# A change to a kernel

A Trainium2 kernel in Tile. Each change is traced through the code before it is run; then its result is given, and at the end why.

## The inputs

From the reference program:

~~~python
D_MODEL = 1024
BATCH = 1
SEQ = 512
DEPTH = 2
HEAD_DIM = 64
N_MIX_HEADS = 4
GROUP_W = N_MIX_HEADS * HEAD_DIM
MIX_W = 4 * GROUP_W
ROPE_THETA = 10000.0
EPS = 1e-6
Q_BLOCK = 128
NEG = -1e30
BIG = 1e9
DIL_PATTERNS = ((128, 1), (512, 4), (2048, 16))
MLA_Q_RANK = 256
MLA_KV_RANK = 128
MLA_NOPE = 64
MLA_ROPE = 32
MLA_V = 64
NSA_KV_DIM = 64
NSA_CMP_LEN = 32
NSA_CMP_STRIDE = 16
NSA_CMP_HID = 256
NSA_SEL_LEN = 64
NSA_N_SEL = 16
NSA_WINDOW = 512
SEL_Q_BLOCK = 64
IN_WIDTHS = (
    GROUP_W, GROUP_W, GROUP_W, GROUP_W,
    MLA_Q_RANK, MLA_KV_RANK, MLA_ROPE, GROUP_W,
    GROUP_W, NSA_KV_DIM, NSA_KV_DIM, NSA_KV_DIM, NSA_KV_DIM,
    NSA_KV_DIM, NSA_KV_DIM, 3 * N_MIX_HEADS, GROUP_W,
    GROUP_W, GROUP_W, GROUP_W, GROUP_W,
)
D_IN = sum(IN_WIDTHS)
kernel_name = "hybrid_parallel_heads_dilated_mla_nsa_stickbreak"
_drawn_inputs = setup_inputs
def setup_inputs(seed: int = 0) -> dict:
    key = jax.random.key(seed)
    ks = jax.random.split(key, 16)
    nrm = lambda k, shape, fan: jax.random.normal(k, shape, jnp.float32) * fan ** -0.5
    gain = lambda k, n: 1.0 + 0.05 * jax.random.normal(k, (DEPTH, n), jnp.float32)
    return {
        "x": jax.random.normal(ks[0], (BATCH, SEQ, D_MODEL), jnp.float32),
        "positions": jnp.broadcast_to(jnp.arange(SEQ, dtype=jnp.int32), (BATCH, SEQ)),
        "w_in": nrm(ks[1], (DEPTH, D_MODEL, D_IN), D_MODEL),
        "w_out": nrm(ks[2], (DEPTH, MIX_W, D_MODEL), MIX_W),
        "g_pre": gain(ks[3], D_MODEL),
        "g_post": gain(ks[4], D_MODEL),
        "mla_g_q": gain(ks[5], MLA_Q_RANK),
        "mla_g_kv": gain(ks[6], MLA_KV_RANK),
        "mla_w_uq": nrm(ks[7], (DEPTH, MLA_Q_RANK, N_MIX_HEADS * (MLA_NOPE + MLA_ROPE)), MLA_Q_RANK),
        "mla_w_ukv": nrm(ks[8], (DEPTH, MLA_KV_RANK, N_MIX_HEADS * (MLA_NOPE + MLA_V)), MLA_KV_RANK),
        "nsa_pos_k": 0.5 * jax.random.normal(ks[9], (DEPTH, NSA_CMP_LEN, NSA_KV_DIM), jnp.float32),
        "nsa_pos_v": 0.5 * jax.random.normal(ks[10], (DEPTH, NSA_CMP_LEN, NSA_KV_DIM), jnp.float32),
        "nsa_k_w1": nrm(ks[11], (DEPTH, NSA_CMP_LEN * NSA_KV_DIM, NSA_CMP_HID), NSA_CMP_LEN * NSA_KV_DIM),
        "nsa_k_w2": nrm(ks[12], (DEPTH, NSA_CMP_HID, NSA_KV_DIM), NSA_CMP_HID),
        "nsa_v_w1": nrm(ks[13], (DEPTH, NSA_CMP_LEN * NSA_KV_DIM, NSA_CMP_HID), NSA_CMP_LEN * NSA_KV_DIM),
        "nsa_v_w2": nrm(ks[14], (DEPTH, NSA_CMP_HID, NSA_KV_DIM), NSA_CMP_HID),
    }
def setup_inputs(seed=0):
    import zlib
    import numpy as np
    out = dict(_drawn_inputs(seed))
    spreads = {}
    factors = {'mla_g_q': 5.169, 'mla_g_kv': 3.126, 'nsa_pos_k': 4.842}
    for name, (base, spread) in spreads.items():
        noise = np.random.default_rng([zlib.crc32(name.encode()), seed]).standard_normal(out[name].shape)
        drawn = base * np.exp(spread * noise) if base else spread * noise
        out[name] = jnp.asarray(drawn.astype(out[name].dtype))
    for name, factor in factors.items():
        out[name] = (out[name] * factor).astype(out[name].dtype)
    return out
~~~

## The kernel

This version passes the check below. Parts that the changes do not touch are left out, as marked.

~~~python
import math
import numpy as np
import concourse.bass as bass
import concourse.bacc as bacc
import concourse.tile as tile
from concourse import mybir
from concourse.bass_utils import run_bass_kernel_spmd
F32 = mybir.dt.float32
F32R = mybir.dt.float32r
I32 = mybir.dt.int32
AF = mybir.ActivationFunctionType
OP = mybir.AluOpType
D = 1024
S = 512
L = 2
NB = 4
EPS = 1e-6
NEG = -1e30
SET_EXP_LN = "natural_log_exp_and_others"
O_AQ, O_AK, O_AV, O_AG = 0, 256, 512, 768
O_CQL, O_CKV, O_KR, O_BG = 1024, 1280, 1408, 1440
O_CQ, O_KC, O_VC, O_KS, O_VS, O_KW, O_VW, O_GL, O_CG = (
    1696, 1952, 2016, 2080, 2144, 2208, 2272, 2336, 2348)
O_DQ, O_DK, O_DV, O_DG = 2604, 2860, 3116, 3372
def _r(a, n):
    return list(range(a, a + n))
def _halves(base):
    x1 = [base + 64 * h + j for h in range(4) for j in range(32)]
    x2 = [base + 64 * h + 32 + j for h in range(4) for j in range(32)]
    return x1, x2
def in_chunks():
    c = {}
    c["cq0"], c["cq1"], c["ckv"] = _r(O_CQL, 128), _r(O_CQL + 128, 128), _r(O_CKV, 128)
    c["K1"] = _r(O_KC, 32) + _r(O_KS, 32) + _r(O_KW, 32) + _r(O_KR, 16) + _r(O_GL, 12) + [-1] * 4
    c["K2"] = _r(O_KC + 32, 32) + _r(O_KS + 32, 32) + _r(O_KW + 32, 32) + _r(O_KR + 16, 16) + [-1] * 16
    c["vsw"] = _r(O_VS, 64) + _r(O_VW, 64)
    c["vc"] = _r(O_VC, 64) + [-1] * 64
    for m, base in (("A", O_AG), ("B", O_BG), ("C", O_CG), ("D", O_DG)):
        c["g" + m + "0"], c["g" + m + "1"] = _r(base, 128), _r(base + 128, 128)
    for m, base in (("Aq", O_AQ), ("Ak", O_AK), ("Cq", O_CQ)):
        c[m + "0"], c[m + "1"] = _halves(base)
    for m, base in (("Av", O_AV), ("Dq", O_DQ), ("Dk", O_DK), ("Dv", O_DV)):
        c[m + "0"], c[m + "1"] = _r(base, 128), _r(base + 128, 128)
    return c
IN_ORDER = ["cq0", "cq1", "ckv", "K1", "K2", "vsw", "vc", "gB0", "gB1",
            "Dq0", "Dk0", "Dv0", "Dq1", "Dk1", "Dv1", "gD0", "gD1",
            "Cq0", "Cq1", "gC0", "gC1",
            "Aq0", "Aq1", "Ak0", "Ak1", "Av0", "Av1", "gA0", "gA1"]
IN_IDX = {n: i for i, n in enumerate(IN_ORDER)}
def uq_cols():
    c = []
    for p in range(2):
        c += _r(192 * p, 64) + _r(192 * p + 96, 64)
    for j in range(2):
        for h in range(4):
            c += _r(96 * h + 64 + 16 * j, 16)
    return c
def ukv_cols():
    c = []
    for h in range(4):
        c += _r(128 * h, 64)
    for h in range(4):
        c += _r(128 * h + 64, 64)
    return c
C_ID, C_COL, C_MA, C_CAUS, C_CMP, C_SEL = 0, 128, 136, 648, 1164, 1292
NCONST = 1324
SM_GQ, SM_GKV, SM_PK, SM_PV, SM_W2K, SM_W2V = 0, 2, 3, 19, 35, 291
NSMALL = 419
def const_array():
    c = np.zeros((128, NCONST), np.float32)
    p = np.arange(128)[:, None]
    c[:, C_ID:C_ID + 128] = np.eye(128, dtype=np.float32)
    d = p - np.arange(516)[None, :] + 384
    n = (d <= 128).astype(int) + (d % 4 == 0) + (d % 16 == 0)
    w = np.where((d >= 0) & (n > 0), 8.0 * np.log(np.maximum(n, 1)), NEG)
    c[:, C_MA:C_MA + 512] = w[:, :512]
    c[:, C_CAUS:C_CAUS + 516] = np.where(d >= 0, 0.0, NEG)
    blk = np.arange(32)[None, :]
    for i in range(NB):
        ok = (blk * 16 + 31 <= 128 * i + p) & (blk < 31)
        c[:, C_CMP + 32 * i:C_CMP + 32 * i + 32] = np.where(ok, 0.0, NEG)
    inv32 = (np.float32(10000.0) ** (-np.arange(32, dtype=np.float32) / np.float32(32))).astype(np.float32)
    inv16 = (np.float32(10000.0) ** (-np.arange(16, dtype=np.float32) / np.float32(16))).astype(np.float32)
    pp = np.arange(128)
    c[:, C_COL] = np.where(pp < 64, inv32[pp % 32], inv16[pp % 16])
    cos = (pp < 32) | ((pp >= 64) & (pp < 80))
    c[:, C_COL + 1] = np.where(cos, 0.25, 0.0)
    c[:, C_COL + 2] = np.where(cos, np.float32(0.5 * math.pi), 0.0)
    c[:, C_COL + 4] = 1.0
    c[0:64, C_SEL:C_SEL + 32] = (pp[0:64, None] % 32 == blk) | (pp[0:64, None] % 32 == 31)
    return c
class Arena:
    def __init__(self, ap, n):
        self.ap, self.n = ap, n
        self.freed = {i: i - n for i in range(n)}
        self.clock = 0
        self.low = n
    def get(self, k=1, soft=False):
        best = None
        pairs = sum(i in self.freed and i + 1 in self.freed for i in range(0, self.n - 1, 2))
        for i in range(0, self.n - k + 1, 1 if k == 1 else 2):
            if all(i + j in self.freed for j in range(k)):
                cost = max(self.freed[i + j] for j in range(k))
                if k == 1 and i ^ 1 in self.freed and pairs <= PAIRS:
                    cost += 1 << 20
                if best is None or cost < best[0]:
                    best = (cost, i)
        if best is None:
            if soft:
                return None
            raise RuntimeError(f"arena is full: {k} of {len(self.freed)} free / {self.n}")
        for j in range(k):
            del self.freed[best[1] + j]
        self.low = min(self.low, len(self.freed))
        return Slot(self, best[1], k)
class Slot:
    def __init__(self, arena, i, k):
        self.arena, self.i, self.k = arena, i, k
        self.ap = arena.ap[:, i * 512:(i + k) * 512]
    def free(self):
        self.arena.clock += 1
        for j in range(self.k):
            self.arena.freed[self.i + j] = self.arena.clock
    def halves(self):
        n = self.k // 2
        return [Slot(self.arena, self.i + n * j, n) for j in range(2)]
    def __getitem__(self, key):
        return self.ap[key]
    def v(self, a):
        return self.ap.rearrange("p (a b) -> p a b", a=a)
NR, NF, NRAW = 72, 23, 4
NSTAT = 360
RING = 12
SOON = 50
MAIN = 50
START = (0, 'c', 1, 'g', 'w', 'w', 'w', 2, 3, 'w')
PRE = 2
WARM = 32
HEAD = 'apvvaaavaavavavvaaaaaaaaavvaavvaavaaaaaaaaaaaaaaavvavvavvaaaaaaavaaavaaaaaavaavaavavvaaavaaaaa'
EARLY = 1000
PAIRS = 1
CFILL = ['uq', 'gB0', 'k0', 'k1', 'k2', 'gB1', 'ukv', 'vsw', 'k3', 'Cq0', 'Cq1', 'vc', 'v0', 'gC0', 'v1', 'v2', 'gC1', 'v3']
LAG = 3
CAT = 3
RATIO = (([4.9, 4.9, 4.9, 4.9], [1.44, 1.44, 1.44, 1.44], [1.23, 1.23, 1.23, 1.23, 1.23, 1.23, 1.23, 1.23], [1.661, 2.16, 1.54, 0.578]), ([5.194, 3.636, 5.194, 5.194], [1.228, 1.228, 1.719, 2.001], [0.927, 0.99, 1.116, 1.107, 0.842, 1.386, 1.429, 1.429], [0.729, 0.992, 0.721, 0.347]))
class Build:
    def __init__(self, nc, tc, aps, pools):
        self.nc, self.tc, self.aps = nc, tc, aps
        sb, ps, dr = pools
        self.R = Arena(sb.tile([128, NR * 512], F32R, name="arena_r"), NR)
        self.F = Arena(sb.tile([128, NF * 512], F32, name="arena_f"), NF)
        self.raw = [sb.tile([128, 1024], F32, name=f"raw{i}") for i in range(NRAW)]
        self.glt = [sb.tile([128, 48], F32, name=f"gl{i}") for i in range(2)]
        self.c = sb.tile([128, NCONST], F32, name="consts")
        self.ones = sb.tile([128, 128], F32R, name="ones")
        self.tab = sb.tile([128, 4, 512], F32, name="tab")
        self.st = sb.tile([128, NSTAT + 1], F32, name="stats")
        self.nst = 0
        self.bank = [ps.tile([128, 512], F32, name=f"bank{i}") for i in range(8)]
        self.idle = {"p": [0, 1, 2], "s": [3, 4], "t": [5, 6], "o": [7]}
        self.owner = {i: t for t, v in self.idle.items() for i in v}
        self.since = [0] * 8
        self.tick = 0
        self.wide = ("p", "s", "t")
        self.xs = dr.tile([S, D], F32, name="xs")
        self.ident = self.c[:, C_ID:C_ID + 128]
        self.items, self.nraw, self.nsplit, self.ntake = [], 0, 0, 0
        self.ring, self.cap = 0, RING
        self.nlo = 0
    def ps(self, *tags):
        i = min((i for t in tags for i in self.idle[t]), key=lambda i: self.since[i])
        self.idle[self.owner[i]].remove(i)
        return self.bank[i]
    def psfree(self, *banks):
        for b in banks:
            i = next(i for i, x in enumerate(self.bank) if x is b)
            assert i not in self.idle[self.owner[i]]
            self.idle[self.owner[i]].append(i)
            self.tick += 1
            self.since[i] = self.tick
    def ahead(self, gen, ratios):
        n = 0
        while True:
            self.ratio = ratios[min(n // 10, len(ratios) - 1)]
            n += 1
            with self.tc.high_priority(offset=MAIN):
                c = next(gen, None)
            if c is None:
                return
            yield c
    def soon(self):
        return self.tc.high_priority(offset=SOON)
    def col(self, n=1):
        if self.nst + n > NSTAT:
            self.nst = 0
        a = self.st[:, self.nst:self.nst + n]
        self.nst += n
        return a
    def cc(self, i):
        return self.c[:, C_COL + i:C_COL + i + 1]
    def plan(self):
        for l in range(L):
            for n in self.order():
                self.items.append([l, n, None])
    def order(self):
        o = ["Dq0", "Dk0", "Dv0", "Dv1", "Dq1", "Dk1", "gD0", "gD1"]
        o += ["cq0", "cq1", "ckv", "K1", "K2"] + CFILL
        o += ["Aq0", "Aq1", "Ak0", "Ak1", "Av0", "Av1", "gA0", "gA1"]
        return o + [f"o{i}" for i in (2, 3, 6, 7, 4, 5, 0, 1)]
    def source(self, l, n):
# ... lines 211 to 219 left out
        if n[0] in "kv":
            i = int(n[1])
            return a["w1" + n[0]][l, 512 * i:512 * i + 512].rearrange("(c p) h -> p c h", p=128), 1024
        i = int(n[1])
        return a["w_out"][l, 128 * i:128 * i + 128], 1024
    def load(self, l, n):
        src, w = self.source(l, n)
        dst = self.raw[self.nraw % NRAW][:, :w]
        if len(src.shape) == 3:
            dst = dst.rearrange("p (c h) -> p c h", c=src.shape[1])
        self.nc.sync.dma_start(dst, src)
        self.nraw += 1
    def split(self, l, n, must):
        nc = self.nc
        w = 512 if n in ("ukv", "vc") else 768 if n == "uq" else 1024
        need = 2 if w == 512 else 4
        if not must and self.ring + need > self.cap:
            return False
        raw = self.raw[self.nsplit % NRAW][:, :w]
        pair = n == "vc" or (n[0] in "kv" and n[1:].isdigit())
        k = 2 if pair else need // 2
        got = []
        for _ in range(need // k):
            h = self.R.get(k, soft=not must)
            if h is None:
                self.free(*got)
                return False
            got.append(h)
        if pair:
            c = 8 if n == "vc" else 2
            for j, h in enumerate(got):
                hv = h.ap.rearrange("p (c t h) -> p c t h", c=c, t=2)
                rv = raw[:, 512 * j:512 * j + 512].rearrange("p (c h) -> p c h", c=c)
                nc.scalar.copy(hv[:, :, 0, :], rv)
                nc.gpsimd.tensor_tensor(hv[:, :, 1, :], rv, hv[:, :, 0, :].bitcast(F32), OP.subtract)
        else:
            h, lo = got
            e = HEAD[self.nsplit]
            if e == "a":
                nc.scalar.copy(h[:, :w], raw)
            else:
                (nc.vector if e == "v" else nc.gpsimd).tensor_copy(h[:, :w], raw)
            for a in range(0, w, 512):
                q = slice(a, min(a + 512, w))
                nc.gpsimd.tensor_tensor(lo[:, q], raw[:, q], h[:, q].bitcast(F32), OP.subtract)
        self.items[self.nsplit][2] = got
        self.ring += need
        self.nsplit += 1
        return True
    def pump(self):
        while True:
            while self.nraw < len(self.items) and self.nraw < self.nsplit + NRAW:
                self.load(*self.items[self.nraw][:2])
            if self.nsplit >= len(self.items):
                return
            if not self.split(*self.items[self.nsplit][:2], self.nsplit <= self.ntake):
                return
    def take(self, l, n):
        it = self.items[self.ntake]
        assert it[0] == l and it[1] == n, (it[:2], l, n)
        self.pump()
        self.ntake += 1
        return it[2]
    def done(self, it):
        for s in it:
            self.ring -= s.k
            s.free()
        self.pump()
    def setup(self):
        nc = self.nc
        nc.scalar.preload_act_table_set(SET_EXP_LN)
        self.eps = self.st[:, NSTAT:]
        nc.vector.memset(self.ones.bitcast(F32), 1.0)
        nc.vector.memset(self.eps, EPS)
        self.zero = self.cc(5)
# ... lines 295 to 324 left out
    def rstd(self, ss, n):
        nc = self.nc
        r = self.col()
        nc.scalar.activation(r, ss, AF.Ln, bias=self.eps, scale=1.0 / n)
        nc.scalar.activation(r, r, AF.Exp, scale=-0.5)
        return r
    def new_h(self):
        self.nh = []
        for _ in range(2):
            q = [self.R.get(4, soft=True) for _ in range(2)]
            self.nh.append([t for s in q for t in (s.halves() if s else [self.R.get(2) for _ in range(2)])])
    def h(self, j, k):
        return self.hT[j][k // 2].v(2)[:, k % 2]
# ... lines 338 to 361 left out
    def load_gain(self, name, l):
        g = self.F.get(2)
        a = self.aps[name]
        self.nc.sync.dma_start(g.ap, bass.AP(tensor=a.tensor, offset=a.offset + l * D, ap=[[0, 128], [1, D]]))
        return g
    def mm3(self, out, wh, wl, xh, xl, start, stop):
        mm = self.nc.tensor.matmul
        mm(out, wh, xh, start=start, stop=False, skip_group_check=True)
        mm(out, wh, xl, start=False, stop=False, skip_group_check=True)
        mm(out, wl, xh, start=False, stop=stop, skip_group_check=True)
    def passes(self, out, it, q, ks):
        mm = self.nc.tensor.matmul
        wh, wl = it[0].v(8), it[1].v(8)
        for k in ks:
            if k < 8:
                mm(out[:, q], wh[:, k, :], self.h(0, k)[:, q], start=k == 0, stop=False, skip_group_check=True)
                mm(out[:, q], wh[:, k, :], self.h(1, k)[:, q], start=False, stop=False, skip_group_check=True)
            else:
                mm(out[:, q], wl[:, k - 8, :], self.h(0, k - 8)[:, q], start=False, stop=k == 15, skip_group_check=True)
    def chunk(self, l, n):
        it = self.take(l, n)
        out = self.ps(*self.wide)
        for ks in ((0, 1, 2), (3, 4, 5), (6, 7, 8, 9), range(10, 16)):
            self.passes(out, it, slice(0, S), ks)
            yield 1300
        self.done(it)
        self.out = out
    def value_passes(self, outs, it, j, b):
        wh, wl = it[0].v(4), it[1].v(4)
        out = outs[b // 2][:, 256 * (b % 2):256 * (b % 2) + 256]
        q = slice(128 * b, 128 * b + 128)
        for k in range(4):
            self.mm3(out, self.h(0, 4 * j + k)[:, q], self.h(1, 4 * j + k)[:, q], wh[:, k], wl[:, k],
                     j == 0 and k == 0 and b % 2 == 0, j == 1 and k == 3)
    def value_out(self, outs):
        vs = [self.R.get(2) for _ in range(2)]
        with self.soon():
            for p, out in enumerate(outs):
                ov = out.rearrange("p (b h c) -> p b h c", b=2, h=4)
                for j, v in enumerate(vs):
                    self.value_parts(v.ap.rearrange("p (e b t c) -> p t b e c", e=2, b=4, t=2)[:, :, 2 * p:2 * p + 2],
                                     ov[:, :, 2 * j:2 * j + 2])
                self.psfree(out)
        return vs
    def value_chunk(self, l, m):
        outs = [self.ps(*self.wide) for _ in range(2)]
        for j in range(2):
            it = self.take(l, f"{m}v{j}")
            for b in range(NB):
                self.value_passes(outs, it, j, b)
                yield 1300
            self.done(it)
        self.vs = self.value_out(outs)
    def chunks(self, l):
        its = [self.take(l, n) for n in ("Dq0", "Dk0", "Dv0", "Dv1")]
        outs = self.pre + [self.ps(*self.wide) for n in its[len(self.pre):]]
        self.pre, self.wide = [], ("p", "s", "t")
# ... lines 419 to 427 left out
        return outs
    def split2(self, src, rows=128, pool=True):
        nc = self.nc
        d = self.R.get(2)
        nc.scalar.copy(d[:rows, 0:512], src)
        e = nc.gpsimd if pool else nc.vector
        e.tensor_tensor(d[:rows, 512:1024], src, d[:rows, 0:512].bitcast(F32), OP.subtract)
        return d
    def dma(self, out, in_):
        if out.dtype == F32R:
            out = out.bitcast(F32)
        if in_.dtype == F32R:
            in_ = in_.bitcast(F32)
        self.nc.sync.dma_start(out, in_)
    def rope(self, p1, p2, cos, sin, rows=128, keep=None):
        nc = self.nc
        x1, x2, t1, t2 = (self.F.get() for _ in range(4))
# ... lines 445 to 460 left out
    def gate(self, l, m, i):
        yield from self.chunk(l, f"g{m}{i}")
        self.gate_out(m, i, self.out)
    def gate_out(self, m, i, out):
        if i == 0:
            self.g[m] = self.F.get(2)
        t, e = self.g[m][:, i * 512:i * 512 + 512], self.F.get()
        with self.soon():
            self.nc.vector.tensor_copy(t, out)
        self.psfree(out)
        self.sigmoid(e.ap, t)
        self.nc.gpsimd.tensor_tensor(t, t, e.ap, OP.mult)
        e.free()
        self.have.add(f"g{m}{i}")
    def sigmoid(self, out, x):
        nc = self.nc
        nc.scalar.activation(out, x, AF.Exp, scale=-1.0)
        nc.scalar.activation(out, out, AF.Ln, bias=1.0)
        nc.scalar.activation(out, out, AF.Exp, scale=-1.0)
    def values(self, out):
        nc = self.nc
        v = self.F.get()
        with self.soon():
            nc.scalar.copy(v.ap, out)
            self.psfree(out)
            t = self.ps(*self.wide)
            for b in range(NB):
                nc.tensor.transpose(t[:, b * 128:b * 128 + 128], v[:, b * 128:b * 128 + 128], self.ident)
            d = self.R.get(2)
            self.value_parts(d.ap.rearrange("p (e b t c) -> p t b e c", e=2, b=4, t=2),
                             t.rearrange("p (b e c) -> p b e c", b=4, e=2))
            self.psfree(t)
        v.free()
        return d
    def value_parts(self, d, src):
        self.nc.scalar.copy(d[:, 0], src)
        self.nc.vector.tensor_tensor(d[:, 1], src, d[:, 0].bitcast(F32), OP.subtract)
# ... lines 498 to 510 left out
    def key_stack(self, p1, p2, s=None):
        s = s or self.R.get(2)
        for j, p in enumerate((p1, p2)):
            self.dma(s[32 * j:32 * j + 32], p)
            self.dma(s[64 + 32 * j:96 + 32 * j], p)
        return s
    def parts(self, r1, r2, rows=128):
        p = self.split2(r1[:rows], rows), self.split2(r2[:rows], rows)
        r1.free()
        r2.free()
        return p
    def free(self, *xs):
        for x in xs:
            x.free()
    def load_small(self, l):
        self.sm = self.F.get()
        self.small = self.sm.ap
        self.nc.sync.dma_start(self.small[:, :NSMALL], self.aps["small"][l])
    def proj_b(self, l):
# ... lines 530 to 572 left out
        def logits(x1):
            t = self.ps(*self.wide)
            for b in range(NB):
                nc.tensor.transpose(t[:, b * 32:b * 32 + 32], x1[96:128, b * 128:b * 128 + 128],
                                    self.c[96:128, C_ID + 96:C_ID + 128])
            self.gl = self.glt[l % 2][:, :]
            self.sigmoid(self.gl.rearrange("p (b j) -> p b j", b=4),
                         t[:, 0:128].rearrange("p (b j) -> p b j", b=4)[:, :, 16:28])
            self.psfree(t)
# ... lines 582 to 584 left out
        K = []
# ... lines 586 to 599 left out
        Q = [self.R.get(2) for _ in range(4)]
# ... lines 601 to 634 left out
        V = [self.R.get(2) for _ in range(2)]
# ... lines 636 to 657 left out
    def evac96(self, out, d):
        nc = self.nc
        with self.soon():
            for j in range(2):
                s = out[64 * j:64 * j + 64]
                nc.scalar.copy(d[j][0:64, 0], s)
                nc.vector.tensor_tensor(d[j][0:64, 1], s, d[j][0:64, 0].bitcast(F32), OP.subtract)
        self.psfree(out)
    def d_query(self, p, out):
        nc = self.nc
        with self.soon():
            for j in range(2):
                s, x = self.R.get(), out[64 * j:64 * j + 64]
                nc.scalar.copy(s[0:64], x)
                nc.vector.tensor_tensor(s[64:128], x, s[0:64].bitcast(F32), OP.subtract)
                self.Dq[2 * p + j] = s
        self.psfree(out)
# ... lines 675 to 687 left out
    def proj_d(self, l, p):
        yield from self.chunk(l, f"Dq{p}")
        self.d_query(p, self.out)
        yield from self.chunk(l, f"Dk{p}")
        self.d_key(p, self.out)
        self.have.add(f"D{p}")
    def proj_cq(self, l):
        yield from self.chunk(l, "Cq0")
        a = self.out
        yield from self.chunk(l, "Cq1")
        p = self.parts(*self.rope(a, self.out, self.tab[:, 0], self.tab[:, 1]))
        self.Cq = self.stacks(p, "q")
        self.free(*p)
        self.have.add("Cq")
    def proj_cv(self, l):
        yield from self.chunk(l, "vsw")
        self.cv = self.values(self.out)
        self.have.add("cv")
# ... lines 706 to 756 left out
    def weave(self, owners):
        while self.ntake < len(self.items):
            g = owners.get(self.items[self.ntake][1])
            if g is None:
                return
            while True:
                c = next(g, -1.0)
                if c < 0:
                    break
                yield c
# ... lines 767 to 794 left out
        wide = lambda x: x.rearrange("p (k n) -> p k n", k=2).unsqueeze(2).to_broadcast([128, 2, n, 32])
# ... lines 796 to 842 left out
    def scores_pair(self, out, br, br2, h):
        k, d = self.ck[br], 512 * (self.ck[br2].i - self.ck[br].i)
        o = out.rearrange("p (b n) -> p b n", b=2)
        for j in range(2):
            x = k[:, 512 * j:512 * j + 128]
            x = bass.AP(tensor=x.tensor, offset=x.offset, ap=[x.ap[0], [d, 2], [1, 128]])
            self.nc.tensor.matmul(o, self.Cq[h][:, 0:128], x, start=j == 0, stop=j == 1, skip_group_check=True)
    def val(self, m, br, h, kb):
        if m == "B":
            v, e = self.B[2][h // 2], h % 2
        elif m == "C":
            v, e = self.cv, br
        else:
            v, e = (self.Av if m == "A" else self.Dv)[h // 2], h % 2
        a = 512 * e + 128 * kb
        return v[:, a:a + 128], v[:, a:a + 64]
# ... lines 859 to 932 left out
        nc.scalar.activation(x.ap, s, AF.Copy, scale=0.125)
# ... lines 934 to 956 left out
    def turn(self, blocks):
        nc = self.nc
        t = self.ps("t")
        for j, b in enumerate(blocks):
            nc.tensor.transpose(t[:, 128 * j:128 * j + 128], b, self.ident)
        w = 128 * len(blocks)
        hi, lo = self.R.get(), self.R.get()
        nc.scalar.copy(hi[:, :w], t[:, :w])
        nc.vector.tensor_tensor(lo[:, :w], t[:, :w], hi[:, :w].bitcast(F32), OP.subtract)
        self.psfree(t)
        return hi, lo
    def pv(self, jobs, first, last):
        mm = self.nc.tensor.matmul
        hi = [(o, v[0], x[0]) for o, v, x in jobs]
        lo = [(o[0:64], v[1], x[1]) for o, v, x in reversed(jobs)]
        for n, (o, v, x) in enumerate(hi + lo):
            mm(o, v, x, start=first and n == 0, stop=last and n == 2 * len(jobs) - 1, skip_group_check=True)
# ... lines 974 to 992 left out
    TURNS = (((0, 0), (1, 0), (2, 0), (3, 0)), ((1, 1), (2, 1), (3, 1), (3, 3)), ((2, 2), (3, 2)))
    def attention(self, m, units):
        steps, tiles, left = [], {}, {}
        turns, pend = [], []
        st = {"o": None, "c": None}
        def soft(segs):
            uh = [((br, h), i) for br, h, i in segs]
            if m == "D":
                t = self.stick([(h, i) for _, h, i in segs])
            else:
                t = self.softmax(m, segs)
            a = 0
            for u, i in uh:
                tiles[u, i] = (t, a)
                a += 128 * (i + 1)
            left[t] = sum(i + 1 for _, _, i in segs)
        def drop(t):
            left[t] -= 1
            if left[t] == 0:
                t.free()
# ... lines 1013 to 1065 left out
        def wants():
            u, k, first, last = pend[0][:4]
            if m == "C":
                yield "cmpv" if k == "c" else "cv"
            if last:
                yield f"g{m}{u[1] // 2}"
        for kind, what, after in steps:
            if kind == "c":
                yield "cmpk"
                st["c"] = self.cmp_soft()
                yield 2100
            else:
                soft(what)
                yield 500
            for _ in range(2 if len(turns) > 3 else 1):
                if turns:
                    s2()
                    yield 430
                    if len(pend) > 1:
                        yield from wants()
                        s3()
                        yield 430
            turns += after
        while turns or pend:
            if turns:
                s2()
                yield 430
            if len(pend) > 1 or not turns:
                yield from wants()
                s3()
                yield 430
    def attention_a(self):
        steps = [([(h, 0) for h in range(4)], []), ([(0, 1), (1, 1)], [(0, 0, 0), (0, 1, 0)]),
                 ([(2, 1), (3, 1)], [(0, 2, 0), (0, 3, 0)])]
        for h in range(4):
            steps += [([(h, 2)], []), ([(h, 3)], [(1, h, 0), (1, h, 1)])]
        tiles, left, turns, pend = {}, {}, [], []
        st = {}
        blocks = {(0, 0): ((0, 0), (1, 0), (1, 1)), (1, 0): ((2, 0), (3, 0), (2, 1), (3, 1)),
                  (1, 1): ((2, 2), (3, 2), (3, 3))}
        def s2():
            e, h, k = turns.pop(0)
            bl = blocks[e, k]
            pend.append((e, h, k, self.turn([tiles[h, i][0][:, tiles[h, i][1] + 128 * kb:tiles[h, i][1] + 128 * kb + 128]
                                             for i, kb in bl])))
            for i, _ in bl:
                t = tiles[h, i][0]
                left[t] -= 1
                if left[t] == 0:
                    t.free()
        def s3():
            e, h, k, pt = pend.pop(0)
            first, last = k == 0, k == e
            if h % 2 == 0 and first:
                st["o"] = self.ps("o")
            o, c = st["o"], 256 * (h % 2)
            jobs, a = [], 0
            for kb in {(0, 0): (0, 1), (1, 0): (0, 1), (1, 1): (2, 3)}[e, k]:
                w = 128 if kb == 2 * e + 1 else 256
                jobs.append((o[:, c + 256 - w:c + 256], self.val("A", 0, h, kb), [x[:, a:a + w] for x in pt]))
                a += w
            self.pv(jobs, first, last)
            self.free(*pt)
            if last and h % 2:
                self.gated("A", o, h // 2, e)
                if h == 3:
                    self.ready += [2 * e, 2 * e + 1]
        def some():
            while len(pend) > (LAG if "gA1" not in self.have else 1) or (pend and not turns and not steps):
                yield "gA1"
                s3()
                yield 430
        while steps or turns:
            after = []
            if steps:
                segs, after = steps.pop(0)
                t = self.softmax("A", [(0, h, i) for h, i in segs])
                a = 0
                for h, i in segs:
                    tiles[h, i] = (t, a)
                    a += 128 * (i + 1)
                left[t] = sum(i + 1 for _, i in segs)
                yield 500
            if turns:
                s2()
                yield 430
                yield from some()
            turns += after
    def out_proj(self, l, b, w, gpost, gpre):
        nc = self.nc
        xr = self.F.get(2)
        src = self.aps["x"] if l == 0 else self.xs
        nc.sync.dma_start(xr.ap, src[128 * b:128 * b + 128])
        mh, ml = self.R.get(2), self.R.get(2)
        for mi, m in enumerate("ABCD"):
            v = self.g[m].v(2)[:, :, 128 * b:128 * b + 128]
            q = slice(2 * mi, 2 * mi + 2)
            nc.scalar.copy(mh.v(8)[:, q], v)
            nc.gpsimd.tensor_tensor(ml.v(8)[:, q], v, mh.v(8)[:, q].bitcast(F32), OP.subtract)
        y = [self.ps(*self.wide), self.ps(*self.wide)]
        last = len(self.ready) == NB and b == self.ready[-1]
        t, junk = self.F.get(2), self.F.get()
        ss = self.col(2)
        cs = (2, 3, 6, 7, 4, 5, 0, 1)
        steps = [(c, half) for half in range(2) for c in cs] if last else [(c, half) for c in cs for half in range(2)]
        for c, half in steps:
            if c not in w:
                w[c] = self.take(l, f"o{c}")
            q = slice(512 * half, 512 * half + 512)
            self.mm3(y[half], mh.v(8)[:, c], ml.v(8)[:, c], w[c][0][:, q], w[c][1][:, q], c == cs[0], c == cs[-1])
            if last and half:
                self.cap = RING
                self.done(w.pop(c))
            if c == cs[-1]:
                with self.soon():
# ... lines 1181 to 1184 left out
        self.free(mh, ml, junk)
        dst = (self.aps["y"] if l == L - 1 else self.xs)[128 * b:128 * b + 128]
        with self.soon():
            nc.vector.tensor_tensor(ss[:, 0:1], ss[:, 0:1], ss[:, 1:2], OP.add)
            r = self.rstd(ss[:, 0:1], D)
            for half in range(2):
                q = slice(512 * half, 512 * half + 512)
                nc.vector.scalar_tensor_tensor(t[:, q], t[:, q], r, xr[:, q], op0=OP.mult, op1=OP.add)
                if last or half:
                    a = 512 * half if last else 0
                    nc.sync.dma_start(dst[:, a:512 * half + 512], t[:, a:512 * half + 512])
        if l < L - 1:
            if b == self.ready[0]:
                self.new_h()
            self.norm_t(b, t, gpre, xr)
# ... lines 1200 to 1203 left out
    def mix(self, main, fill):
        debt = 0.0
        for c in main:
            if isinstance(c, str):
                while c not in self.have:
                    debt -= max(next(fill) or 0.0, 0.0)
                continue
            debt = min(debt + max(c, 0.0) * self.ratio, 4000.0)
            while debt > 0:
                n = next(fill, None)
                debt = 0.0 if n is None else debt - max(n, 0.0)
        for _ in fill:
            pass
    def run(self):
        self.plan()
        nc, c = self.nc, self.aps["consts"]
        xs = [self.F.get(2) for _ in range(NB)]
        self.setup()
        for step in START:
            if step == "g":
                gpre = self.load_gain("g_pre", 0)
            elif step == "c":
                nc.sync.dma_start(self.c[:, 0:C_MA], c[:, 0:C_MA])
            elif step == "w":
                self.load(*self.items[self.nraw][:2])
            else:
                nc.sync.dma_start(xs[step].ap, self.aps["x"][128 * step:128 * step + 128])
        nc.sync.dma_start(self.c[:, C_MA:], c[:, C_MA:])
        warm = self.ps("o")
        for n in range(WARM):
            nc.tensor.matmul(warm[:, 0:128], self.ones, self.ones, start=True, stop=True)
        self.psfree(warm)
        self.new_h()
        self.pre = [self.ps(*self.wide) for _ in range(PRE)]
        self.wide = ("p", "s", "t", "o")
        for b in range(NB):
            with self.tc.high_priority(offset=EARLY if b < 2 else 0):
                self.norm_t(b, xs[b], gpre)
            xs[b].free()
        gpre.free()
        self.pump()
        self.trig()
        for l in range(L):
            self.layer(l)
    def chain(self, *gens):
        for g in gens:
            yield from g
    def layer(self, l):
        self.g, self.have, self.ready, self.ended = {}, set(), [], False
        self.Dq, self.Dk, self.Dv = [None] * 4, [None] * 2, [None] * 2
        self.hT = self.nh
        self.load_small(l)
        outs = self.chunks(l)
        self.d_query(0, outs[0])
        self.d_key(0, outs[1])
        self.Dv = self.value_out(outs[2:])
        self.wide = ("p",)
        self.mix(self.main(l), self.fill(l))
    def main(self, l):
# ... lines 1263 to 1268 left out
        for p in range(2):
            yield from self.ahead(self.attention("B", [(0, 2 * p), (0, 2 * p + 1)]), RATIO[l][1][2 * p:2 * p + 2])
            self.free(*self.B[0][2 * p:2 * p + 2], *self.B[1][2 * p:2 * p + 2], self.B[2][p])
        yield "Cq"
        yield from self.ahead(self.attention("C", [(br, h) for h in range(4) for br in range(2)]), RATIO[l][2])
        self.free(self.kcmp, self.vcmp, *self.Cq, *self.ck, self.cv)
        yield "A"
        yield from self.ahead(self.attention_a(), RATIO[l][3])
        self.free(*self.Aq, *self.Ak, *self.Av)
        self.ended = True
        self.wide = ("p", "s", "t")
    def fill(self, l):
        yield from self.proj_d(l, 1)
        yield from self.gate(l, "D", 0)
        yield from self.gate(l, "D", 1)
        b = self.proj_b(l)
        for c in b:
            if c < 0:
                break
            yield c
        own = {n: self.gate(l, n[1], int(n[2])) for n in ("gB0", "gB1", "gC0", "gC1")}
        own["vsw"], cq, k, v = self.proj_cv(l), self.proj_cq(l), self.compress(l, "k"), self.compress(l, "v")
        own["Cq0"] = own["Cq1"] = cq
        own["uq"] = own["ukv"] = b
        own["vc"] = self.proj_vc(l)
        for i in range(4):
            own[f"k{i}"], own[f"v{i}"] = k, v
        yield from self.weave(own)
        yield from self.proj_a(l)
        yield from self.gate(l, "A", 0)
        yield from self.gate(l, "A", 1)
        self.free(*[s for v in self.hT for s in v])
        self.cap = 32
        self.pump()
        gpost = self.load_gain("g_post", l)
        gpre = self.load_gain("g_pre", l + 1) if l < L - 1 else None
        w = {}
        for n in range(NB):
            while n >= len(self.ready):
                yield None
            yield from self.out_proj(l, self.ready[n], w, gpost, gpre)
        self.cap = RING
        self.free(gpost, *self.g.values())
        if gpre is not None:
            gpre.free()
def build(nc, tc, aps):
    with tc.tile_pool(name="sb", bufs=1) as sb, \
            tc.tile_pool(name="ps", bufs=1, space=bass.MemoryType.PSUM) as ps, \
            tc.tile_pool(name="dr", bufs=1, space=bass.MemoryType.DRAM) as dr:
        b = Build(nc, tc, aps, (sb, ps, dr))
        b.run()
        return b
def layout(inputs):
    f = lambda n: np.ascontiguousarray(inputs[n])
    w = f("w_in")
    wz = np.concatenate([w, np.zeros((L, D, 1), w.dtype)], axis=2)
    ch = in_chunks()
    cols = np.array([ch[n] for n in IN_ORDER])
    wi = wz[:, :, cols].reshape(L, 8, 128, len(IN_ORDER), 128).transpose(0, 3, 2, 1, 4)
    wi = np.ascontiguousarray(wi).reshape(L, len(IN_ORDER), 128, 1024)
    for m, o in (("Av", O_AV), ("Dv", O_DV)):
        v = w[:, :, o:o + 256].reshape(L, 2, 4, 128, 256).transpose(0, 1, 3, 2, 4).reshape(L, 2, 128, 1024)
        for j in range(2):
            wi[:, IN_IDX[f"{m}{j}"]] = v[:, j]
    uq = f("mla_w_uq")[:, :, uq_cols()].reshape(L, 2, 128, 3, 128).transpose(0, 2, 3, 1, 4)
    sm = np.zeros((L, 128, NSMALL), w.dtype)
    sm[:, :, SM_GQ:SM_GQ + 2] = f("mla_g_q").reshape(L, 2, 128).transpose(0, 2, 1)
    sm[:, :, SM_GKV] = f("mla_g_kv")
    for n, at in (("nsa_pos_k", SM_PK), ("nsa_pos_v", SM_PV)):
        sm[:, :, at:at + 16] = f(n).reshape(L, 16, 2, 64).transpose(0, 2, 3, 1).reshape(L, 128, 16)
    k2 = f("nsa_k_w2").reshape(L, 2, 128, 64).transpose(0, 2, 1, 3)
    sm[:, :, SM_W2K:SM_W2K + 256] = np.concatenate([k2, k2], axis=3).reshape(L, 128, 256)
    sm[:, :, SM_W2V:SM_W2V + 128] = f("nsa_v_w2").reshape(L, 2, 128, 64).transpose(0, 2, 1, 3).reshape(L, 128, 128)
    a = {
        "x": f("x")[0], "positions": f("positions")[0],
        "w_in": wi, "w_out": f("w_out"),
        "g_pre": f("g_pre"), "g_post": f("g_post"),
        "w_uq": uq.reshape(L, 128, 768), "w_ukv": f("mla_w_ukv")[:, :, ukv_cols()],
        "w1k": f("nsa_k_w1"), "w1v": f("nsa_v_w1"), "small": sm, "consts": const_array(),
    }
    return {k: np.ascontiguousarray(v) for k, v in a.items()}
def kernel(**inputs):
    a = layout(inputs)
    nc = bacc.Bacc("TRN2", target_bir_lowering=False, num_devices=1, dynamic_dma_scratch_size=1024)
    aps = {n: nc.dram_tensor(n, v.shape, mybir.dt.from_np(v.dtype), kind="ExternalInput").ap() for n, v in a.items()}
    aps["y"] = nc.dram_tensor("y", (S, D), F32, kind="ExternalOutput").ap()
    with tile.TileContext(nc, schedule_with_timeline_sim=True) as tc:
        build(nc, tc, aps)
    r = run_bass_kernel_spmd(nc, [a], core_ids=[0])
    return r.results[0]["y"].reshape(1, S, D)
~~~

## The check

Each version is built for the chip and then run in the instruction-level simulator with its race detector on. The run must end, and the outputs must be finite and agree with the reference within bounds. A version can fail by a data race, a semaphore race, a deadlock, NaN or inf, wrong values, a read of memory that it has not written, or a refusal by the build. The simulator fills memory that was never written with NaN and refuses most reads of bytes that still belong to an earlier tile. Tile gives a tile its slot at its first write; tiles of one tag take their slots in the order in which the code first writes them, while other ready work may be reordered; a deadlock over slots is found when the kernel is built. The race detector takes semaphore waits and drains, with what follows from them, as order. Queue order serves between TensorE's matmuls and transposes, except in the row-tile case below; on another engine it does not order a compute instruction's write after an earlier compute instruction's read, whatever the distance. It also counts as data races, when nothing orders them, two engines on one PSUM bank and 32-partition quadrant, reads included; two matmuls from different row tiles of one tiling mode into one bank and quadrant; and two Pool instructions in which different Q7 cores both read or both write the same 16 partitions, the cores being counted from each operand's start partition. A wait on an engine's compute instruction covers its earlier compute instructions. Most reads of SBUF or PSUM bytes last written under another tensor's name are refused, padding included.

## Change 1, to the kernel above

~~~diff
--- before.py
+++ after.py
@@ -1,3 +1,4 @@
+import heapq
 import math
 import numpy as np
 import concourse.bass as bass
@@ -1311,12 +1312,194 @@
         self.free(gpost, *self.g.values())
         if gpre is not None:
             gpre.free()
+class Order:
+    ENGINES = {"PE": 0, "Activation": 1, "DVE": 2, "Pool": 3, "SP": 4}
+    SEES = (20, 0, 0, 40, -5)
+    def __init__(self, nc, tc):
+        self.tc = tc
+        self.ins = [i for i in nc.cur_bb.bb.instructions if i.opcode != "TilePoolBoundary"]
+        self.known = {}
+        self.eng = [self.ENGINES[str(i.engine).split(".")[-1]] for i in self.ins]
+        self.cost = [self.costs(i, e) for i, e in zip(self.ins, self.eng)]
+        self.graph()
+    def shape(self, x):
+        b = getattr(x, "bass_ap", None)
+        if b is None:
+            return None
+        dims = [tuple(d) for d in b.ap]
+        n = 1
+        for _, m in dims[1:]:
+            n *= m
+        home = "D" if type(b.tensor).__name__ != "Tile" else b.tensor.name[0]
+        return home, dims[0][1], n, "32r" in str(b.dtype)
+    def costs(self, i, e):
+        src = [s for s in map(self.shape, i.ins) if s]
+        dst = [s for s in map(self.shape, i.outs) if s]
+        n = max((s[2] for s in dst + src), default=0)
+        psum = any(s[0] == "b" for s in src)
+        locks, extra = False, 0
+        if e == 0:
+            n, extra = src[0][2], src[0][1]
+            if src[0][3]:
+                t = max(n / 2.27 * 1.04 + 3, 60)
+            else:
+                t = n * 0.84 if i.is_transpose else n * 1.76 + 60
+            return t, n / 2.27 + (200 if src[0][3] else 255), locks, extra
+        if e == 1:
+            t = 185 + 0.845 * n - 35 * psum + 195 * (len(dst) > 1)
+            if i.opcode == "LoadActFuncSet":
+                t = 1283
+            elif len(src) > 1 and str(getattr(i, "func", "")).endswith("Copy"):
+                t += 95
+            return t - 85, t + 45, locks, extra
+        if e == 2:
+            t = 165 + 1.02 * n
+            if i.opcode == "Memset":
+                t = 60 + 0.83 * n
+            elif i.opcode == "Reciprocal":
+                t = 155 + 5 * n
+            elif i.opcode == "TensorCopy" and not psum:
+                t, locks = 165 + 0.51 * n, True
+            elif i.opcode == "TensorTensor":
+                locks = not psum
+            elif i.opcode == "TensorScalarPtr":
+                wide = sum(s[2] >= max(2, n // 2) for s in src)
+                if i.is_tensor_tensor_scan:
+                    t, locks = 155 + 2.07 * n, True
+                elif wide > 1 and not psum:
+                    t, locks = 230 + 1.02 * n, True
+                elif n <= 16:
+                    t = 190
+                elif not psum:
+                    t, locks = 165 + 0.8 * n, True
+            return t - 65, t + 40, locks, extra
+        if e == 3:
+            t = 195 + 2.13 * n
+            return t - 20, t + 40, True, extra
+        inside = bool(src) and src[0][0] != "D" and dst[0][0] != "D"
+        return 640 if inside else 520, 1950, locks, 4 * max(s[1] * s[2] for s in dst)
+    def cells(self, x):
+        b = getattr(x, "bass_ap", None)
+        if b is None or type(b.tensor).__name__ != "Tile":
+            return ()
+        dims = tuple(tuple(d) for d in b.ap)
+        key = (b.tensor.name, b.offset, dims)
+        if key not in self.known:
+            shape = tuple(b.tensor.shape)
+            if b.tensor.name.startswith("bank"):
+                got = [(key[0], 0)]
+            elif b.tensor.name.startswith("xs"):
+                end = b.offset + sum(s * (m - 1) for s, m in dims)
+                got = [(key[0], c) for c in range(b.offset // 65536, end // 65536 + 1)]
+            else:
+                row = int(np.prod(shape[1:]))
+                p, col = divmod(b.offset, row)
+                end = col + sum(s * (m - 1) for s, m in dims[1:] if s > 0)
+                col += sum(s * (m - 1) for s, m in dims[1:] if s < 0)
+                wide = 16 if row > 512 else 1
+                last = p + (dims[0][1] - 1 if dims[0][0] else 0)
+                got = [(key[0], 100000 * q + c) for q in range(p // 16, last // 16 + 1)
+                       for c in range(col // wide, end // wide + 1)]
+            self.known[key] = got
+        return self.known[key]
+    def graph(self):
+        writer, readers, bank, table, sin = {}, {}, {}, None, None
+        self.after = []
+        for k, i in enumerate(self.ins):
+            d = set()
+            rd = [c for x in i.ins for c in self.cells(x)]
+            wr = [c for x in i.outs for c in self.cells(x)]
+            for b in {c for c in rd + wr if c[0].startswith("bank")}:
+                last = bank.setdefault(b, {})
+                d.update(j for e, j in last.items() if e != self.eng[k] or e == 0)
+                last[self.eng[k]] = k
+            rd, wr = ([c for c in x if not c[0].startswith("bank")] for x in (rd, wr))
+            for c in rd + wr:
+                if c in writer:
+                    d.add(writer[c])
+            for c in wr:
+                d.update(readers.pop(c, ()))
+                writer[c] = k
+            for c in rd:
+                readers.setdefault(c, []).append(k)
+            if self.eng[k] == 1:
+                if i.opcode == "LoadActFuncSet":
+                    d.update(j for j in range(k) if self.eng[j] == 1)
+                    table = k
+                elif table is not None:
+                    d.add(table)
+            d.discard(k)
+            self.after.append(sorted(d))
+        self.then = [[] for _ in self.ins]
+        for k, d in enumerate(self.after):
+            for j in d:
+                self.then[j].append(k)
+    def rank(self):
+        tail = [0.0] * len(self.ins)
+        for k in reversed(range(len(self.ins))):
+            tail[k] = max((tail[j] + self.cost[k][0 if self.eng[j] == self.eng[k] else 1] for j in self.then[k]),
+                          default=self.cost[k][1])
+        return [i.bass_priority - TAIL * t for i, t in zip(self.ins, tail)]
+    def run(self):
+        rank = self.rank()
+        left = [len(d) for d in self.after]
+        ready = [0.0] * len(self.ins)
+        end = [0.0] * len(self.ins)
+        self.start = [0.0] * len(self.ins)
+        later, now = [[[] for _ in range(5)] for _ in range(2)]
+        free = [0.0] * 5
+        self.order = [[] for _ in range(5)]
+        dma = pool = dve = 0.0
+        rows = None
+        for k, n in enumerate(left):
+            if n == 0:
+                heapq.heappush(later[self.eng[k]], (0.0, rank[k], k))
+        for _ in self.ins:
+            t, e = min((free[e] if now[e] else max(free[e], later[e][0][0]), e) for e in range(5) if now[e] or later[e])
+            while later[e] and later[e][0][0] <= t:
+                _, p, k = heapq.heappop(later[e])
+                heapq.heappush(now[e], (p, k))
+            k = heapq.heappop(now[e])[1]
+            busy, lat, locks, extra = self.cost[k]
+            wait = 0.0
+            if e == 0:
+                if rows not in (None, extra) and {rows, extra} != {96, 128}:
+                    t += 100
+                rows = extra
+            elif e == 2 and locks:
+                wait = max(0.0, pool - 150 - t)
+                dve = t + lat - 40 + wait
+            elif e == 3:
+                wait = max(0.0, dve - 140 - t)
+                pool = t + lat - 40 + wait
+            self.start[k] = t
+            free[e] = t + busy + wait
+            end[k] = t + lat + wait
+            if e == 4:
+                dma = end[k] = max(end[k], dma) + extra / 270.0
+            self.order[e].append(k)
+            for j in self.then[k]:
+                f = self.eng[j]
+                ready[j] = max(ready[j], free[e] if f == e != 4 else end[k] + self.SEES[f])
+                left[j] -= 1
+                if left[j] == 0:
+                    heapq.heappush(later[f], (ready[j], rank[j], j))
+        self.span = max(end)
+    def keep(self):
+        edge = mybir.DependencyInfo(mybir.DependencyClass.NoSync, mybir.DependencyReason.DATA)
+        for o in self.order:
+            for a, b in zip(o, o[1:]):
+                self.tc.add_manual_dep(self.ins[b], self.ins[a].name, edge, reason="order")
+TAIL = 0.0005
 def build(nc, tc, aps):
     with tc.tile_pool(name="sb", bufs=1) as sb, \
             tc.tile_pool(name="ps", bufs=1, space=bass.MemoryType.PSUM) as ps, \
             tc.tile_pool(name="dr", bufs=1, space=bass.MemoryType.DRAM) as dr:
         b = Build(nc, tc, aps, (sb, ps, dr))
         b.run()
+        o = Order(nc, tc)
+        o.run()
+        o.keep()
         return b
 def layout(inputs):
     f = lambda n: np.ascontiguousarray(inputs[n])
~~~

### Trace

1. The diff, hunk by hunk.
- Hunk 1 adds `import heapq`.
- Hunk 2 adds class `Order` (`costs`, `cells`, `graph`, `rank`, `run`, `keep`) and `TAIL`. It touches no tile, bank, tag or semaphore. It reads the traced instructions and adds manual edges.
- In the same hunk, `build` calls `Order(nc, tc)`, `o.run()` and `o.keep()` after `b.run()`, inside the three pools.

2. What reaches the program. Only `keep` does: `self.tc.add_manual_dep(self.ins[b], self.ins[a].name, edge, reason="order")` for neighbours a, b in one engine's list. The edge is `NoSync`, between two instructions of one engine. No operand changes, no instruction is added or removed, and Tile's own data edges stay. Two questions follow. Can the edges form a cycle with Tile's edges? Can the new order change values or lose a wait?

3. Is `run` a topological order of `after`? An instruction enters `later` only when `left[j] == 0`, so after all of its `after` set were popped. Every instruction is popped once, over `for _ in self.ins`. Since `after[k]` holds only indices below k, some instruction is always ready and the `min` never sees an empty set. The global pop sequence respects `after`, and each `self.order[e]` is a subsequence of it. A cycle therefore needs a Tile edge j→k that `after` does not imply, with k popped before j.

4. SBUF cells. For `arena_r`, row = 72·512 = 36864 and `wide` = 16. Take slot 5, partitions 64 to 127: offset 64·36864 + 2560, so p = 64, col = 2560, end = 3071. That gives q = 4..7 and c = 160..191. The largest c is 36863 // 16 = 2303, below 100000, so keys do not collide. Slots are 512-aligned, so the cells cover each byte range and are never narrower than it. The `stats` tile has row 361 and `wide` = 1, one cell per column. The `glt` tiles, with row 48, also get one cell per column. Strided patterns are covered from first to last element, as in `scores_pair` with `[d, 2]`, where a negative d lowers `col`. Broadcast steps of 0 add nothing. `after` is at least as strict as byte overlap here.

5. Read and write bookkeeping. `for c in rd + wr` adds the last writer, which covers read-after-write and write-after-write. `readers.pop(c, ())` adds write-after-read. For the in-place `activation(r, r, AF.Exp, scale=-0.5)`, the writer becomes k, the earlier readers are popped, and k is appended as reader. `d.discard(k)` has no self edge to remove. The next writer sees k both ways. A reused `raw[self.nraw % NRAW]` slot works out as follows: load 4 writes raw0 and picks up the `scalar.copy` and `gpsimd.tensor_tensor` readers of load 0. That order is kept.

6. PSUM banks. Each `bank{i}` is one cell. An access depends on the last access of every other engine, and on TensorE's own last access (`e == 0`). The three matmuls of `mm3`, `start=start` first, are thus chained per bank in traced order. The Trainium skill, "PSUM — Partial Sum Buffer", states that a first matmul clears the written-bits of its whole bank on the quadrants it writes, so this order matters. In `value_passes`, b = 0 starts the bank with `start=True`, and b = 1 writes columns 256 to 511 later with `start=False`. The per-bank chain preserves that, as it does the `hi + lo` order in `pv`.

7. The gap in step 6: two accesses of ScalarE, or two of VectorE, to one bank get no direct edge, and `last` keeps only the newest. Take `evac96`: ScalarE reads s (j = 0), VectorE reads s, ScalarE reads (j = 1), VectorE reads (j = 1). The engines alternate, so the chain is complete through the cross edges. Now suppose ScalarE reads A1 and A2 follow each other and a matmul W comes next. W depends on A2 only, and Tile also needs A1→W. A cycle through A1→W needs A1 placed behind something that depends on W. A1 and A2 share the same producing matmuls, A1 has the earlier trace position, and `TAIL` shifts rank by 0.0005 per ns of tail. For this cycle A1 would have to lag past W's consumers, which come a whole matmul group later. In the printed code the PSUM readers alternate engines or are single: `sigmoid` in `logits` reads `t` once, and `gate_out` reads once. No printed pair opens this gap.

8. `xs` in DRAM. A block is 128·1024 = 131072 elements, two cells of 65536. Block b covers cells 2b and 2b+1. The last block's half stores span nearly the whole block and map to the same cells. Layer 1's `nc.sync.dma_start(xr.ap, src[128 * b:128 * b + 128])` follows the layer 0 stores in `after`, if the DRAM tile shows as type `Tile` under a name starting `xs`. The load is also tied by the reuse of its `F` slot, and is traced a layer later. Stores to `y` cover disjoint rows or columns.

9. Activation tables. `LoadActFuncSet` depends on every earlier ScalarE instruction, and later ones depend on it. Any table switch traced for `trig` keeps its place. The variable `sin` is set and never used. The Trainium skill, "ScalarE: Activation LUTs", warns that a function missing from the active set gives wrong values silently. The chain through `table` keeps each traced activation between the same two loads.

10. Waits. DMA neighbours on SP get only an issue-order edge. Completion is still waited on through Tile's semaphores, which are assigned after the order is fixed. The same holds for same-engine write-after-read and for the cross-engine bank pairs. Matmuls from different row tiles, such as the `x1[96:128, ...]` transposes, keep their per-bank predecessor, so the pairs that meet in a bank are those of the passing version. Pool pairs on overlapping bytes keep their data edges.

11. Slots and space. Every tile has its own name in a `bufs=1` pool and lives for the whole kernel, so no order can starve a slot. SBUF and PSUM totals are unchanged.

12. Python faults at build. `costs` indexes `src[0]` for TensorE, whose instructions here are matmuls and transposes with operands. For SP, `max` runs over `dst`, and every SP instruction printed is a DMA with an output. `ENGINES` has five keys, and the printed code uses no `nc.any`. The Trainium skill does not say what the attribute names are.

13. Left out, among others: the bodies of `softmax`, `stick`, `gated`, `cmp_soft`, `norm_t` and `rope`, which hold further bank accesses.

14. Weighing. The change adds ordering edges only, drawn from a sequence that respects a dependence graph at least as coarse as the byte overlaps. The riskiest item is a build-time cycle through the per-bank `last` table. It is closed for the printed code by `d.update(j for e, j in last.items() if e != self.eng[k] or e == 0)` together with the alternating readers. A race from new Pool neighbours or a builder refusal ranks below that. The forecast is a pass.

Verdict before the run: it passes the check (chance of passing: 76 in 100).

### Result

The version deadlocked.

~~~text
DeadlockException: Deadlock detected!
  line 1538, in kernel: with tile.TileContext(nc, schedule_with_timeline_sim=True) as tc:
~~~

## Trying a fix

Step 7 describes this gap, then dismisses it. The message names only line 1538, the context's exit. `if e != self.eng[k] or e == 0` drops same-engine links; the pair that closes the cycle likely lies in left-out bodies.

~~~diff
--- before.py
+++ after.py
@@ -1412,5 +1412,5 @@
             for b in {c for c in rd + wr if c[0].startswith("bank")}:
                 last = bank.setdefault(b, {})
-                d.update(j for e, j in last.items() if e != self.eng[k] or e == 0)
+                d.update(last.values())
                 last[self.eng[k]] = k
             rd, wr = ([c for c in x if not c[0].startswith("bank")] for x in (rd, wr))
~~~

With every engine's last access taken, the accesses to one bank form a full chain in traced order, so no matmul can be popped before any earlier reader of its bank, and same-engine writes and reads there are ordered too. The edges still point backwards, so `run` ends. No tile or bank is added. The risk is a second cycle from an ordering edge outside the banks that `cells` does not see. Chance of passing: 62 in 100.

The patched version passed the check.

The run confirms that linking every access of a bank to the last access of each engine, its own included, clears the deadlock; the patched version was not run on a chip. Where the pair lies is a guess at left-out lines, and no run names it. The patch cures the fault. The rest of the change stays.

## Why change 1 failed

The rule comes from the code: `keep` turns each engine's list into edges, so `after` must imply every edge that Tile draws, or the two sets can close a cycle. For PSUM it did not. `graph` strips bank cells from the writer and reader tables with `if not c[0].startswith("bank")`, so the bank rule alone orders a bank. Two consecutive ScalarE or VectorE accesses to one bank thus get no edge through it, even when the first writes what the second reads, and `last[self.eng[k]] = k` forgets the first.

Which pair closed the cycle is not shown; it likely lies in left-out bodies. The printed parts of the kernel before the change add no manual edges, so nothing there opposed Tile's order.

On a chip. The build stops while the instructions are being ordered, so no program exists and nothing reaches a chip.

The trace in hindsight. Step 7 found the gap and closed it on absence: "No printed pair opens this gap." Step 13 listed unseen bodies with more bank accesses, yet step 14 still forecast a pass. Step 7 modelled only two reads followed by a matmul. It did not consider a ScalarE or VectorE write to the bank, nor another engine's read coming next, which needs no "whole matmul group". It also leaned on trace position, while `rank` uses `bass_priority`, which `soon` and `ahead` shift, and `run` picks only among ready instructions.

Step 5 passed over the line that removes bank cells from `rd` and `wr`. Step 14's "at least as coarse as the byte overlaps" is therefore false for banks, and the line it quoted as closing the risk is the faulty one. The counts in steps 4 and 8 hold.

To carry over. When a change fixes each engine's order with manual edges computed from its own dependence graph, check for each memory that this graph implies every edge the scheduler draws, those between same-engine accesses to one PSUM bank included. A gap in that graph stays open while kernel bodies that touch the banks are unseen.
